# A change to a kernel

A Trainium2 kernel in raw Bass. Each change is traced through the code before it is run; then its result is given, and at the end why.

## The inputs

From the reference program:

~~~python
D_MODEL = 1024
BATCH = 1
SEQ = 256
DEPTH = 2
N_MIXERS = 4
N_PER_MIXER = tuple((DEPTH - m + N_MIXERS - 1) // N_MIXERS for m in range(N_MIXERS))
PLE_DIM = 256
ROPE_THETA = 10000.0
EPS = 1e-6
Q_BLOCK = 128
D_FF = (-((-8 * D_MODEL) // 3) + 255) // 256 * 256
GLA_HEADS = 4
GLA_DK = D_MODEL // 2
GLA_DV = D_MODEL
GLA_HK = GLA_DK // GLA_HEADS
GLA_HV = GLA_DV // GLA_HEADS
GLA_RANK = 16
GLA_TAU = 16.0
GLA_CHUNK = 64
GLA_IN = 2 * GLA_DK + 2 * GLA_DV + 2 * GLA_RANK
DIFF_HEAD_DIM = 64
DIFF_HEADS = D_MODEL // (2 * DIFF_HEAD_DIM)
DIFF_IN = 3 * D_MODEL
SSD_D_INNER = 2 * D_MODEL
SSD_HEAD_DIM = 64
SSD_HEADS = SSD_D_INNER // SSD_HEAD_DIM
SSD_GROUPS = 8
SSD_STATE = 128
SSD_CONV = 5
SSD_CHUNK = 128
SSD_CONV_DIM = SSD_D_INNER + 2 * SSD_GROUPS * SSD_STATE
SSD_IN = SSD_D_INNER + SSD_CONV_DIM + 2 * SSD_HEADS
DIL_PAIRS = ((128, 1), (512, 4), (2048, 16))
DIL_GROUPS = len(DIL_PAIRS)
DIL_HEADS = 16
DIL_HEAD_DIM = 64
DIL_WIDTH = DIL_HEADS * DIL_HEAD_DIM
def setup_inputs(seed=0):
    out = dict(first_inputs(seed))
    for name, value in second_inputs(seed + 1).items():
        if name != "x":
            out[name + "_2"] = value
    return out
def setup_inputs(seed=0):
    import zlib
    import numpy as np
    out = dict(_drawn_inputs(seed))
    spreads = {}
    factors = {'ple_norm': 4.369,
     'gla_b_gate_f': 8.0,
     'gla_b_gate_b': 8.0,
     'diff_lam_q1': 4.683,
     'diff_lam_k1': 6.922,
     'diff_lam_q2': 3.745,
     'diff_lam_k2': 6.36,
     'norm_g_2': 4.069,
     'q_norm_g_2': 8.0,
     'k_norm_g_2': 8.0}
    for name, (base, spread) in spreads.items():
        noise = np.random.default_rng([zlib.crc32(name.encode()), seed]).standard_normal(out[name].shape)
        drawn = base * np.exp(spread * noise) if base else spread * noise
        out[name] = jnp.asarray(drawn.astype(out[name].dtype))
    for name, factor in factors.items():
        out[name] = (out[name] * factor).astype(out[name].dtype)
    return out
~~~

## The kernel

This version passes the check below. Parts that the changes do not touch are left out, as marked.

~~~python
import math
from contextlib import ExitStack
import numpy as np
import concourse.bass as bass
from concourse import mybir
from concourse.alu_op_type import AluOpType as ALU
F32 = mybir.dt.float32
F32R = mybir.dt.float32r
U32 = mybir.dt.uint32
ACT = mybir.ActivationFunctionType
AXX = mybir.AxisListType.X
P = 128
SEQ, D = 256, 1024
TT = SEQ // P
KT = D // P
NW = 512
EPS = 1e-6
FF = (-((-8 * D) // 3) + 255) // 256 * 256
FKT = FF // P
FT = FF // 256
PLE = 256
HALF = D // 2
GLA_H, GLA_HK, GLA_HV, GLA_C, GLA_R = 4, 128, 256, 64, 16
GLA_K = GLA_H * GLA_HK
DF_H, DF_HD = 8, 64
LAMBDA_INIT = 0.8 - 0.6 * math.exp(-0.3)
MB_H, MB_HD = 16, 64
CONV_K = 3
IN, OUT = KT // 2, [KT // 4] * 4
LAYER = [IN] * FT + [FKT // 2] * 2 + [IN, 1] * 2
TILES = [1] + [IN] * 6 + [IN] * 2 + LAYER
GLA_IN, GLA_OUT, FFN_IN0 = 0, 7, 9
# ... lines 33 to 41 stand in the diff
TILES += [IN] * 8 + [IN] * 2
CV_OUT = CV_IN + 8
MB_IN = CV_OUT + 2
TILES += [IN] * 8 + OUT
MB_OUT = MB_IN + 8
END = [0]
for _n in TILES:
# ... lines 49 to 51 left out
AHEAD = 6
def plan(first, tiles, steps):
    base = END[first]
    found = [(base + u, 1, n, step, arg) for u, row in steps.items() for n, (step, arg) in enumerate(row)]
# ... lines 56 to 67 stand in the diff
    _steps.setdefault(_u, []).append(_step)
MB_PLAN = plan(MB_IN, 8, _steps)
MB_QK = (0, 1, 3, 4)
C_NORM, C_GLA, C_DF, C_QG, C_KG, C_CONV, N_COLS = 0, 64, 66, 67, 68, 69, 69 + KT * CONV_K
K_ID, K_TRI, K_MASK, K_COS, K_SIN, K_DIST, N_CONST = 0, 128, 384, 640, 768, 896, 896 + 384
R_GQ, R_GK, R_LAM, N_ROWS = 0, 128, 256, 512
T_BANKS = (4, 5, 6, 7)
class Count:
    def __init__(self, sem):
        self.sem, self.value, self.turn, self.rate = sem, {}, None, {}
    def up(self, name, by=1):
        self.value[name] = self.value.get(name, 0) + by
        return self.value[name]
    def wait(self, eng, name, value):
        if self.turn is not None:
            eng.wait_ge(self.sem(name), self.turn * self.rate[name] + value)
        elif value > 0:
            eng.wait_ge(self.sem(name), value)
    def enter(self, turn, rate):
        self.turn, self.rate, self.before = turn, rate, dict(self.value)
# ... lines 88 to 93 left out
def build(nc, stream, x, p, cols_d, rows_d, consts_d, wgate_d, out):
    ctx = ExitStack()
    with ctx:
        def sb(name, shape, dt=F32, scope=ctx):
            return scope.enter_context(nc.sbuf_tensor(name, shape, dt))
        sems = {}
        def sem(name):
            if name not in sems:
                sems[name] = ctx.enter_context(nc.semaphore(name))
            return sems[name]
        bank = [ctx.enter_context(nc.psum_tensor(f"bank{b}", [P, NW], F32)) for b in range(8)]
# ... lines 105 to 108 left out
        X = (sb("x_hi", [P, KT, SEQ], F32R), sb("x_lo", [P, KT, SEQ], F32R))
        Y = (sb("y_hi", [P, KT, SEQ], F32R), sb("y_lo", [P, KT, SEQ], F32R))
        PT = (sb("p_hi", [P, 2, SEQ], F32R), sb("p_lo", [P, 2, SEQ], F32R))
        p_tok = sb("p_tok", [P, 2, TT, PLE])
        cols = sb("cols", [P, N_COLS])
# ... lines 114 to 119 left out
        neg_half = sb("neg_half", [P, 16])
        rstd_q = sb("rstd_q", [P, TT])
        ident = consts[:, K_ID:K_ID + P]
# ... lines 123 to 127 left out
        qkT = sb("gla_qkT", [P, 2, GLA_H * SEQ], scope=s)
# ... lines 129 to 152 left out
        sig = sb("ple_gate", [P, TT, NW], scope=s)
        gated = sb("ple_gated", [P, TT, NW], scope=s)
        s.close()
# ... lines 156 to 173 stand in the diff
        cu = sb("cv_u", [P, 2, SEQ + CONV_K - 1], scope=s)
        cc = sb("cv_c", [P, 4, SEQ], scope=s)
        s.close()
        s = phase()
        mtok = sb("mb_tok", [P, 2, TT, NW], scope=s)
        msq = sb("mb_sq", [P, TT, NW], scope=s)
# ... lines 180 to 183 left out
        mss = sb("mb_ss", [P, 3, TT * 8], scope=s)
# ... lines 185 to 193 left out
        def layer(n):
            return (FFN_IN0, FFN_OUT0, PLE0) if n == 0 else (FFN_IN1, FFN_OUT1, PLE1)
        @block.sync
        def _(sp):
# ... lines 198 to 212 left out
            for half in range(2):
                sp.wait_ge(sem("h_new"), 28 + 2 * (half + 1))
                sp.dma_start(out.rearrange("(t p) d -> p t d", p=P)[:, :, half * HALF:(half + 1) * HALF],
                             h[:, :, half * HALF:(half + 1) * HALF]).then_inc(sem("out_done"), 16)
            sp.wait_ge(sem("out_done"), 32)
# ... lines 218 to 232 stand in the diff
                    .then_inc(sem("pool_step"), 1)
                c.wait(pool, "pool_step", c.up("pool_step"))
                power(ms[:, j, 0, :], ms[:, j, 1, :], rstd[:, j, :], TT, 1.0 / D).then_inc(sem("rstd"), 1)
            nc.gpsimd.memset(neg_half[:, :], -0.5).then_inc(sem("pool_step"), 1)
            c.wait(pool, "pool_step", c.up("pool_step"))
            row_norm(0)
            pool.wait_ge(sem("rstd"), 1)
            nc.gpsimd.tensor_scalar(rstd_q[:, :], rstd[:, 0, :], GLA_HK ** -0.5, None, ALU.mult)\
                .then_inc(sem("rstd_q"), 1)
            pool.wait_ge(sem("gla_sq"), TT * GLA_H)
# ... lines 243 to 255 stand in the diff
                pool.wait_ge(sem("mb_ss"), TT * (t + 1))
                power(mss[:, 0, :], mss[:, 1, :], mss[:, 2, :], TT * 8, 1.0 / MB_HD).then_inc(sem("mb_rstd"), 1)
        @block.scalar
        def _(act):
            c = Count(sem)
            pos = [0]
            A = nc.scalar.activation
            def split_to(end):
                for u in range(pos[0], min(end, UNITS)):
                    c.wait(act, f"raw{u % RAW}", 16 * (u // RAW + 1))
                    if u >= RING:
                        c.wait(act, "w_used", u - RING + 1)
                    w = 256 if u == 0 else 2 * NW
                    A(whi[:, u % RING, 0:w], raw[:, u % RAW, 0:w], ACT.Copy).then_inc(sem("w_hi"), 1)
                pos[0] = max(pos[0], min(end, UNITS))
            def lhs_hi(dst, gain, banks):
                for b in banks:
                    c.wait(act, "lhs_filled", c.up("lhs_filled"))
                    kt = 2 * (b - T_BANKS[0])
                    for k in range(2):
                        scale = 1.0 if gain is None else gain(kt + k)
                        last = A(dst[0][:, kt + k, :], bank[b][:, k * SEQ:(k + 1) * SEQ], ACT.Copy, scale=scale)
# ... lines 278 to 283 stand in the diff
                for t in range(TT):
                    c.wait(act, "stats", c.value.get("stats", 0))
                    A(junk[:, :], h[:, t, half * HALF:(half + 1) * HALF], ACT.Square,
                      accum_out=stats[:, j, half, t:t + 1]).then_inc(sem("stats"), 1)
                    c.up("stats")
            def next_lhs(j, dst, tile):
# ... lines 290 to 296 left out
            def evacuate(tile, j, dst, width, signal, func=ACT.Copy, scale=None):
                split_to(END[tile + 1] + AHEAD)
                act.wait_ge(sem("rstd"), j + 1)
                c.wait(act, "w_used", END[tile + 1])
                for t in range(TT):
                    A(dst(t), bank[2 * (tile % 2) + t][:, 0:width], func,
                      scale=(scale if scale is not None else rstd[:, j, :])[:, t:t + 1]).then_inc(sem(signal), 1)
# ... lines 304 to 335 left out
            for g in range(4):
                act.wait_ge(sem("gla_kDt_filled"), g + 1)
                A(kDt[:, g // 2, g % 2, :], bank[T_BANKS[g]][:, :], ACT.Copy).then_inc(sem("gla_kDt"), 1)
            evacuate(GLA_IN + 6, 0, lambda t: gr[:, t, NW:2 * NW], NW, "gla_in", func=ACT.Silu)
            for g in range(4):
                act.wait_ge(sem("gla_head"), 2 * (g // 2) + 2)
                for k in range(2):
                    c.wait(act, "gla_sq", c.value.get("gla_sq", 0))
                    hd = 2 * (g // 2) + k
                    A(junk[:, 0:GLA_HV], bank[2 * (g % 2) + g // 2][:, k * GLA_HV:(k + 1) * GLA_HV], ACT.Square,
                      accum_out=oss[:, 0, (g % 2) * GLA_H + hd:(g % 2) * GLA_H + hd + 1]).then_inc(sem("gla_sq"), 1)
                    c.up("gla_sq")
            lhs_hi(Y, lambda kt: cols[:, C_GLA + kt % 2:C_GLA + kt % 2 + 1], T_BANKS)
# ... lines 349 to 355 stand in the diff
                    for k in range(TT):
                        A(sg[:, (t - tin) % 2, k, :], bank[2 * (t % 2) + k][:, 0:256], ACT.Silu,
                          scale=rstd[:, j, k:k + 1]).then_inc(sem("ffn_silu"), 1)
# ... lines 359 to 383 left out
                for half in range(2):
# ... lines 385 to 392 left out
                    if half == 0:
                        split_to(END[t + 2] + 2 + AHEAD)
                        lhs_hi(Y if src is X else X, norm_gain(j + 1), (4, 5))
                        squares(j + 1, 0)
                split_to(END[tple + 4] + 1 + AHEAD)
# ... lines 398 to 458 stand in the diff
                c.wait(act, "w_used", END[t + 1])
                for k in range(TT):
                    A(cact[:, (t - CV_IN) % 2, k, 0, :], bank[2 * (t % 2) + k][:, 2 * P:3 * P], ACT.Copy,
                      scale=rstd[:, 6, k:k + 1])
                    A(cact[:, (t - CV_IN) % 2, k, 1, :], bank[2 * (t % 2) + k][:, 3 * P:4 * P], ACT.Silu,
                      scale=rstd[:, 6, k:k + 1]).then_inc(sem("cv_act"), 1)
# ... lines 465 to 483 left out
                        act.wait_ge(sem("mb_ss"), TT * m)
                    act.wait_ge(sem("mb_in"), TT * (t + 1))
                    for k in range(TT):
                        A(msq[:, k, :], mtok[:, m % 2, k, :], ACT.Square).then_inc(sem("mb_sq"), 1)
# ... lines 488 to 526 left out
        def _(dve):
# ... lines 528 to 530 left out
            def split_to(end):
                for u in range(pos[0], min(end, UNITS)):
                    c.wait(dve, "w_hi", u + 1)
                    w = 256 if u == 0 else 2 * NW
                    V.tensor_tensor(wlo[:, u % RING, 0:w], raw[:, u % RAW, 0:w],
                                    whi[:, u % RING, 0:w].bitcast(F32), ALU.subtract).then_inc(sem("w_lo"), 1)
                pos[0] = max(pos[0], min(end, UNITS))
# ... lines 538 to 544 left out
                            .then_inc(sem("lhs"), 1)
# ... lines 546 to 550 left out
                    last.then_inc(sem("lhs"), 1)
            def norm_gain(j):
                return lambda kt: cols[:, C_NORM + j * KT + kt:C_NORM + j * KT + kt + 1]
            def residual(tile, half):
                split_to(END[tile + 1] + AHEAD - 2)
                c.wait(dve, "w_used", END[tile + 1])
                for t in range(TT):
                    V.tensor_tensor(h[:, t, half * HALF:(half + 1) * HALF], h[:, t, half * HALF:(half + 1) * HALF],
                                    bank[2 * (tile % 2) + t][:, :], ALU.add).then_inc(sem("h_new"), 1)
            def mixer_out(tile, j, dst):
                residual(tile, 0)
                split_to(END[tile + 1] + 2 + AHEAD)
# ... lines 563 to 568 stand in the diff
            V.memset(zT[32:33, :], 1.0).then_inc(sem("gla_ones"), 1)
            split_to(END[2] + AHEAD)
            dve.wait_ge(sem("gla_zT_filled"), 1)
            V.tensor_copy(zT[0:32, :], bank[4][0:32, 0:SEQ]).then_inc(sem("gla_zT"), 1)
            split_to(END[3] + AHEAD)
            for g in range(4):
                dve.wait_ge(sem("gla_ln"), g + 1)
                V.scalar_tensor_tensor(la[:, g % 2, (g // 2) * GLA_K:(g // 2 + 1) * GLA_K], bank[T_BANKS[g]][:, :],
                                       0.0, gtmp[:, g, :], ALU.min, ALU.subtract).then_inc(sem("gla_la"), 1)
# ... lines 578 to 641 left out
                def product(t):
                    split_to(END[t + 1] + AHEAD)
                    for k in range(TT):
                        c.wait(dve, "ffn_silu", c.up("ffn_silu"))
                        V.scalar_tensor_tensor(mid[:, (t - tin) % 2, k, :], bank[2 * (t % 2) + k][:, 256:512],
                                               rstd[:, j, k:k + 1], sg[:, (t - tin) % 2, k, :],
                                               ALU.mult, ALU.mult).then_inc(sem("ffn_mid"), 1)
# ... lines 649 to 692 left out
                                        gated[:, k, :], ALU.add).then_inc(sem("h_new"), 1)
# ... lines 694 to 700 left out
            for w in range(2):
                for m in range(2):
# ... lines 703 to 707 left out
                    V.tensor_tensor(rot[:, w, 1, :, lo + HD2:hi], sin[:, :, HD2:DF_HD],
                                    g[:, 0:HD2].unsqueeze(1).to_broadcast([P, TT, HD2]), ALU.mult)\
                        .then_inc(sem("df_rot"), 1)
            lrow = rows[:, R_LAM:R_LAM + 4 * DF_HD].rearrange("p (a b e) -> p a b e", a=2, b=2)
            V.tensor_tensor(do[:, 0, 0:2 * DF_HD].rearrange("p (a e) -> p a e", a=2),
                            lrow[:, :, 0, :], lrow[:, :, 1, :], ALU.mult).then_inc(sem("df_lam"), 1)
# ... lines 714 to 720 stand in the diff
                                    AXX, ALU.add).then_inc(sem(sig_ss), 1)
            def head_unit(t, tok, ss, sig_rstd, signal):
                dve.wait_ge(sem(sig_rstd), t + 1)
                for k in range(TT):
# ... lines 725 to 743 stand in the diff
                                                   sn[:, m, u, :].unsqueeze(1).to_broadcast([P, 4, HD2]), ALU.mult)
                    last.then_inc(sem("df_swap"), 1)
                    dve.wait_ge(sem("df_swap"), TT * t + k + 1)
# ... lines 747 to 806 stand in the diff
                split_to(END[t + 1] + AHEAD)
                for k in range(TT):
                    c.wait(dve, "cv_act", c.up("cv_act"))
                    for m in range(2):
                        src = bank[2 * (t % 2) + k][:, (1 - m) * P:(2 - m) * P]
# ... lines 812 to 821 left out
                def step(ins):
                    ins.then_inc(sem("cv_step"), 1)
                    c.wait(dve, "cv_step", c.up("cv_step"))
# ... lines 825 to 878 left out
            def mb_y(g):
                dve.wait_ge(sem("mb_o"), 2 * (g + 1))
                dve.wait_ge(sem("mb_in"), TT * (7 + g))
                V.tensor_tensor(mz[:, :, g * NW:(g + 1) * NW], mz[:, :, g * NW:(g + 1) * NW],
                                mo[:, :, g * NW:(g + 1) * NW], ALU.mult).then_inc(sem("mb_y"), 1)
# ... lines 884 to 890 stand in the diff
                    mb_max(arg)
                elif step == "av" and arg % 4 == 3:
                    mb_o(arg)
# ... lines 894 to 901 left out
        def _(pe):
            c = Count(sem)
            T = nc.tensor
            free = {}
            def claim(b):
                if b in free:
                    c.wait(pe, *free[b])
            def product(tile, lhs, signal, kt0=0, need=None, hooks=(), width=NW, by=1, beside=None, part=None):
                pair = 2 * (tile % 2)
                hooks = dict(hooks)
                n = TILES[tile]
                for k in range(n):
                    if beside is not None:
                        beside(END[tile] + k)
                    if k in hooks:
                        hooks[k]()
# ... lines 918 to 925 stand in the diff
                    for t in range(TT):
                        for kk in range(each):
                            kt = kt0 + 2 * k + kk
# ... lines 929 to 938 left out
            def lhs_T(src, banks):
                need = []
                for b in banks:
                    claim(b)
                    for k in range(2):
                        for t in range(TT):
                            kt = 2 * (b - T_BANKS[0]) + k
# ... lines 946 to 949 left out
                    need.append(free[b])
                return need
# ... lines 952 to 962 stand in the diff
                product(tile + 1, lhs, signal, hooks=[(2, lambda: got.extend(h_T(0, version)))])
                return got
            pe.wait_ge(sem("consts_in"), 16)
            pe.wait_ge(sem("x_in"), 16)
            need = lhs_T(h, T_BANKS)
# ... lines 968 to 1137 left out
                c.up("h_new", 4)
                return half1
            half = ffn(0, X, got)
# ... lines 1141 to 1205 stand in the diff
                claim(b)
                for m in range(2):
                    for tt in range(TT):
# ... lines 1209 to 1292 left out
def _units(w, tiles):
    k = w.shape[0]
    return np.concatenate([w[:, t].reshape(k // 256, 2, P, NW).transpose(0, 2, 1, 3).reshape(k // 256, P, 2 * NW)
                           for t in tiles])
def _plain(n):
    return [slice(t, t + NW) for t in range(0, n, NW)]
def _ordered(width, *tiles):
    return [slice(t * width, (t + 1) * width) for t in tiles]
def _parts(w):
    return np.concatenate([_units(w[k:k + HALF], _plain(D)) for k in (0, HALF)])
# ... lines 1303 to 1309 left out
    up = same & (i[:, None] <= i[None, :])
    down = same & (i[:, None] >= i[None, :])
    strict = same & (i[:, None] > i[None, :])
    half = DF_HD // 2
# ... lines 1314 to 1322 left out
def kernel(**inputs):
# ... lines 1324 to 1330 left out
    def layer(n):
        gate, proj = _units(a["ple_w_gate"][n], _plain(D)), _units(a["ple_w_proj"][n], _plain(D))
        return [_units(a["ffn_w_in"][n], _grouped(2 * FF, 2, 256)), _units(a["ffn_w_out"][n], _plain(D)),
# ... lines 1334 to 1340 stand in the diff
             a["ple_norm"][1], a["norm_g_2"][0], a["norm_g_2"][1]]
    cols = np.concatenate(
        [g.reshape(-1, P).T for g in norms + [a["gla_g_out"][0], a["diff_g_sub"][0]]]
# ... lines 1344 to 1360 left out
~~~

## The check

Each version is built for the chip and then run in the instruction-level simulator with its race detector on. The run must end, and the outputs must be finite and agree with the reference within bounds. A version can fail by a data race, a semaphore race, a deadlock, NaN or inf, wrong values, a read of memory that it has not written, or a refusal by the build. The simulator fills memory that was never written with NaN and refuses most reads of bytes that still belong to an earlier tile.

## Change 1, to the kernel above

~~~diff
--- before.py
+++ after.py
@@ -33,9 +33,9 @@
 FFN_OUT0 = FFN_IN0 + FT
 PLE0 = FFN_OUT0 + 2
 DF_IN = PLE0 + 4
-TILES += [IN] * 6 + [IN] * 2 + LAYER
+TILES += [IN] * 6 + OUT + LAYER
 DF_OUT = DF_IN + 6
-FFN_IN1 = DF_OUT + 2
+FFN_IN1 = DF_OUT + 4
 FFN_OUT1 = FFN_IN1 + FT
 PLE1 = FFN_OUT1 + 2
 CV_IN = PLE1 + 4
@@ -56,12 +56,32 @@
     found += [(END[first + t + 1], 2, 0, "tile", t) for t in range(tiles)]
     return [(u, step, arg) for u, _, _, step, arg in sorted(found, key=lambda x: x[:3])]
 _steps = {1: [("second", 0)]}
+for _n, _u in enumerate(((5, 6, 8), (8, 10, 13), (13, 15, 17))):
+    for _step, _at in zip(("sums", "rope", "qkT"), _u):
+        _steps.setdefault(_at, []).append((_step, _n))
+_steps.setdefault(21, []).extend([("av", _h) for _h in range(4)] + [("osq", 0)])
+_steps.setdefault(25, [])
+for _h in range(DF_H):
+    _u = 14 + _h if _h < 4 else 15 + _h
+    for _step, _at in (("scores", _u), ("soft", _u + 1), ("aT", _u + 2)):
+        _steps.setdefault(_at, []).append((_step, _h))
+for _u, _step in ((16, "rope"), (18, "sums"), (18, "qkT")):
+    _steps[_u].append((_step, 3))
+_steps.setdefault(22, []).append(("osums", 0))
+_steps.setdefault(23, []).append(("norm", 0))
+_steps.setdefault(24, []).append(("half", 0))
+_steps[25].extend([("av", _h) for _h in range(4, DF_H)] + [("osq", 1)])
+_steps.setdefault(26, []).append(("osums", 1))
+_steps.setdefault(27, []).append(("norm", 1))
+_steps.setdefault(28, []).append(("half", 1))
+DF_PLAN = plan(DF_IN, 6, _steps)
+_steps = {1: [("second", 0)]}
 for _h in range(MB_H):
     _u = 12 + _h if _h < 8 else 16 + _h
     _pT = _u + (3 if _h < 12 else 2)
     for _step, _at in (("scores", _u), ("exp", _u + 1), ("pT", _pT), ("av", _pT + (2 if _h < 14 else 1))):
         _steps.setdefault(_at, []).append((_step, _h))
-for _n, _u in enumerate(((4, 6, 7), (8, 10, 11), (17, 19, 20), (20, 22, 23))):
+for _n, _u in enumerate(((4, 6, 8), (8, 10, 12), (17, 19, 20), (20, 22, 23))):
     for _step, _at in zip(("sums", "unit", "qkT"), _u):
         _steps.setdefault(_at, []).append((_step, _n))
 for _u, _step in ((29, ("z", 0)), (31, ("half", 0)), (34, ("z", 1)), (35, ("half", 1))):
@@ -156,18 +176,18 @@
         s = phase()
         dtok = sb("df_tok", [P, 2, TT, NW], scope=s)
         dsq = sb("df_sq", [P, TT, NW], scope=s)
-        dm2 = sb("df_m2", [P, TT, NW], scope=s)
+        dp = sb("df_p", [P, 2, 2, TT, SEQ], scope=s)
+        daT = sb("df_aT", [P, 4, NW], scope=s)
+        dm2 = sb("df_m2", [P, NW], scope=s)
         dT = sb("df_qkT", [P, 2, DF_H, SEQ], scope=s)
         dv = sb("df_v", [P, TT, D], scope=s)
         do = sb("df_o", [P, TT, D], scope=s)
         rot = sb("df_rot", [P, 2, 2, TT, P], scope=s)
         dss = sb("df_ss", [P, 3, TT * 8], scope=s)
-        dstat = sb("df_stat", [P, 2, 16], scope=s)
+        dqr = sb("df_q_rstd", [P, 2, TT * 8], scope=s)
+        dstat = sb("df_stat", [P, DF_H, 16], scope=s)
         lam = sb("df_lam", [P, 8], scope=s)
         s.close()
-        dp = dtok[:, :, :, :].rearrange("p a t n -> p (a t n)").rearrange("p (b c q k) -> p b c q k", b=2, c=2, q=TT)
-        da = dsq[:, :, :].rearrange("p b (q k) -> p b q k", q=TT)
-        daT = dm2
         s = phase()
         cact = sb("cv_act", [P, 2, TT, 2, P], scope=s)
         cprod = sb("cv_prod", [P, 2, TT, 2, P], scope=s)
@@ -218,15 +238,12 @@
         @block.gpsimd
         def _(pool):
             c = Count(sem)
-            def power(src, mean, dst, n, scale, gain=None):
-                nc.gpsimd.tensor_scalar(mean, src, scale, EPS, ALU.mult, ALU.add).then_inc(sem("pool_step"), 1)
+            def step(ins):
+                ins.then_inc(sem("pool_step"), 1)
                 c.wait(pool, "pool_step", c.up("pool_step"))
-                last = nc.gpsimd.tensor_tensor(dst, mean, neg_half[:, 0:n], ALU.pow)
-                if gain is not None:
-                    last.then_inc(sem("pool_step"), 1)
-                    c.wait(pool, "pool_step", c.up("pool_step"))
-                    last = nc.gpsimd.tensor_scalar(dst, dst, gain, None, ALU.mult)
-                return last
+            def power(src, mean, dst, n, scale, eps=EPS):
+                step(nc.gpsimd.tensor_scalar(mean, src, scale, eps, ALU.mult, ALU.add))
+                return nc.gpsimd.tensor_tensor(dst, mean, neg_half[:, 0:n], ALU.pow)
             def row_norm(j):
                 pool.wait_ge(sem("stats"), 4 * (j + 1))
                 nc.gpsimd.tensor_tensor(ms[:, j, 0, :], stats[:, j, 0, :], stats[:, j, 1, :], ALU.add)\
@@ -243,13 +260,25 @@
             power(oss[:, 0, :], oss[:, 1, :], oss[:, 2, :], TT * GLA_H, 1.0 / GLA_HV).then_inc(sem("gla_rstd"), 1)
             for j in (1, 2, 3):
                 row_norm(j)
-            for t in range(4):
-                pool.wait_ge(sem("df_ss"), TT * (t + 1))
-                power(dss[:, 0, :], dss[:, 1, :], dss[:, 2, :], TT * 8, 1.0 / DF_HD).then_inc(sem("df_rstd"), 1)
+            for m in range(4):
+                pool.wait_ge(sem("df_ss"), TT * (m + 1))
+                dst, by = (dqr[:, m // 3, :], DF_HD ** 0.5) if m in (0, 3) else (dss[:, 2, :], 1.0)
+                power(dss[:, 0, :], dss[:, 1, :], dst, TT * 8, by * by / DF_HD, by * by * EPS)\
+                    .then_inc(sem("df_rstd"), 1)
             for g in range(2):
+                r0 = dstat[:, 4 * g:4 * g + 4, 12:14].rearrange("p a q -> p q a")
+                view = [dss[:, n, 0:8].rearrange("p (q a) -> p q a", q=TT) for n in range(3)]
+                pool.wait_ge(sem("df_recip"), 2 * 4 * (g + 1))
+                if g == 0:
+                    pool.wait_ge(sem("df_rstd"), 4)
+                else:
+                    pool.wait_ge(sem("df_y"), 1)
+                step(nc.gpsimd.tensor_tensor(view[1], r0, r0, ALU.mult))
                 pool.wait_ge(sem("df_oss"), TT * (g + 1))
-                power(dss[:, 0, 0:8], dss[:, 1, 0:8], dss[:, 2, 0:8], 8, 1.0 / (2 * DF_HD), 1.0 - LAMBDA_INIT)\
-                    .then_inc(sem("df_orstd"), 1)
+                step(nc.gpsimd.tensor_tensor(view[0], view[0], view[1], ALU.mult))
+                by = 1.0 / (1.0 - LAMBDA_INIT)
+                step(power(dss[:, 0, 0:8], dss[:, 1, 0:8], dss[:, 2, 0:8], 8, by * by / (2 * DF_HD), by * by * EPS))
+                nc.gpsimd.tensor_tensor(view[2], view[2], r0, ALU.mult).then_inc(sem("df_orstd"), 1)
             for j in (4, 5, 6, 7):
                 row_norm(j)
             for t in range(4):
@@ -278,6 +307,13 @@
                     last.then_inc(sem("lhs_hi"), 1)
             def norm_gain(j):
                 return lambda kt: cols[:, C_NORM + j * KT + kt:C_NORM + j * KT + kt + 1]
+            def mixer_lhs(j, dst, out):
+                split_to(END[out + 4] - 1 + AHEAD + 1)
+                lhs_hi(dst, norm_gain(j), (4, 5))
+                squares(j, 0)
+                split_to(END[out + 4] + 1 + AHEAD)
+                lhs_hi(dst, norm_gain(j), (6, 7))
+                squares(j, 1)
             def squares(j, half):
                 if j:
                     act.wait_ge(sem("h_new"), 4 * (j - 1) + 2 * (half + 1))
@@ -349,7 +385,10 @@
             def ffn(n, src):
                 tin, tout, tple = layer(n)
                 j = 3 * n + 1
-                next_lhs(j, src, tin - 2)
+                if n == 0:
+                    next_lhs(j, src, tin - 2)
+                else:
+                    mixer_lhs(j, src, tin - 4)
                 def tile(t):
                     split_to(END[t + 1] + AHEAD)
                     c.wait(act, "w_used", END[t + 1])
@@ -398,61 +437,68 @@
                 lhs_hi(Y if src is X else X, norm_gain(j + 1), (6, 7))
                 squares(j + 1, 1)
             ffn(0, X)
-            for t in range(6):
-                dst = (lambda k, t=t: dtok[:, t % 2, k, :]) if t < 4 else \
-                    (lambda k, t=t: dv[:, k, (t - 4) * NW:(t - 3) * NW])
-                split_to(END[DF_IN + t] + 1 + AHEAD)
-                if 2 <= t < 4:
+            def df_tile(t):
+                if t >= 4:
+                    evacuate(DF_IN + t, 3, lambda k: dv[:, k, (t - 4) * NW:(t - 3) * NW], NW, "df_in")
+                    return
+                if t >= 2:
                     act.wait_ge(sem("df_T_filled"), 2 * (t - 1))
-                if t >= 2:
-                    for b in range(2):
-                        g = 2 * (t - 2) + b
-                        act.wait_ge(sem("df_T_filled"), g + 1)
-                        hd = 4 * ((t - 2) % 2) + 2 * b
-                        A(dT[:, (t - 2) // 2, hd:hd + 2, :],
-                          bank[T_BANKS[g % 4]][:, :].rearrange("p (a s) -> p a s", a=2), ACT.Copy)\
-                            .then_inc(sem("df_T"), 1)
-                evacuate(DF_IN + t, 3, dst, NW, "df_in")
-                if t < 4:
-                    if t:
-                        act.wait_ge(sem("df_ss"), TT * t)
-                    act.wait_ge(sem("df_in"), TT * (t + 1))
-                    for k in range(TT):
-                        A(dsq[:, k, :], dtok[:, t % 2, k, :], ACT.Square).then_inc(sem("df_sq"), 1)
+                evacuate(DF_IN + t, 3, lambda k: dtok[:, t % 2, k, :], NW, "df_in")
+                if t:
+                    act.wait_ge(sem("df_ss"), TT * t)
+                act.wait_ge(sem("df_in"), TT * (t + 1))
+                for k in range(TT):
+                    A(dsq[:, k, :], dtok[:, t % 2, k, :], ACT.Square).then_inc(sem("df_sq"), 1)
+            def df_qkT(t):
+                for b in range(2):
+                    act.wait_ge(sem("df_T_filled"), 2 * t + b + 1)
+                    hd = 4 * (t // 2) + 2 * b
+                    A(dT[:, (0, 1, 1, 0)[t], hd:hd + 2, :], bank[6 + b][:, :].rearrange("p (a s) -> p a s", a=2),
+                      ACT.Copy).then_inc(sem("df_T"), 1)
             def df_exp(hd):
-                act.wait_ge(sem("df_max"), 3 * (hd + 1))
                 if hd >= 2:
-                    act.wait_ge(sem("df_a"), 2 * (hd - 1))
+                    act.wait_ge(sem("df_aT_filled"), hd - 1)
                 for m in range(2):
+                    act.wait_ge(sem("df_max"), 4 * hd + 2 * (m + 1))
                     for q in range(TT):
-                        A(dp[:, hd % 2, m, q, :], bank[T_BANKS[2 * (hd % 2) + m]][:, q * SEQ:(q + 1) * SEQ], ACT.Exp,
-                          scale=DF_HD ** -0.5, bias=dstat[:, hd % 2, 4 + 2 * m + q:5 + 2 * m + q],
-                          accum_out=dstat[:, hd % 2, 8 + 2 * m + q:9 + 2 * m + q]).then_inc(sem("df_exp"), 1)
+                        col = q * 8 + 2 * (hd % 4) + m
+                        A(dp[:, hd % 2, m, q, :], bank[4 + m][:, q * SEQ:(q + 1) * SEQ], ACT.Exp,
+                          scale=dqr[:, hd // 4, col:col + 1], bias=dstat[:, hd, 4 + 2 * m + q:5 + 2 * m + q],
+                          accum_out=dstat[:, hd, 8 + 2 * m + q:9 + 2 * m + q]).then_inc(sem("df_exp"), 1)
             def df_copy(hd):
                 act.wait_ge(sem("df_aT_filled"), hd + 1)
-                if hd >= 2:
-                    act.wait_ge(sem("df_av"), hd - 1)
-                A(daT[:, hd % 2, :], bank[hd % 2][:, :], ACT.Copy).then_inc(sem("df_aT"), 1)
-            act.wait_ge(sem("df_lam"), 2)
-            A(lam[:, 2:4], lam[:, 0:2], ACT.Exp).then_inc(sem("df_lamexp"), 1)
-            df_exp(0)
-            for hd in range(DF_H):
-                if hd + 1 < DF_H:
-                    df_exp(hd + 1)
-                df_copy(hd)
-                if hd % 4 == 3:
-                    act.wait_ge(sem("df_av"), hd + 1)
-                    g = hd // 4
-                    for q in range(TT):
-                        A(do[:, q, g * NW:(g + 1) * NW], bank[2 + q][:, :], ACT.Copy).then_inc(sem("df_o"), 1)
-            for g in range(2):
-                act.wait_ge(sem("df_a"), 2 * DF_H)
-                act.wait_ge(sem("df_o"), TT * (g + 1))
+                if hd >= 4:
+                    act.wait_ge(sem("df_av"), hd - 3)
+                A(daT[:, hd % 4, :], bank[6][:, :], ACT.Copy).then_inc(sem("df_aT"), 1)
+            def df_out(hd):
+                act.wait_ge(sem("df_av"), hd + 1)
+                A(do[:, :, (hd - 1) * P:(hd + 1) * P], bank[7 - hd // 2 % 2][:, :].rearrange("p (q n) -> p q n", q=TT),
+                  ACT.Copy).then_inc(sem("df_o"), 1)
+            def df_osq(g):
+                act.wait_ge(sem("df_ss"), TT * 4)
+                act.wait_ge(sem("df_o"), 2 * (g + 1))
                 if g:
                     act.wait_ge(sem("df_oss"), TT * g)
                 for q in range(TT):
                     A(dsq[:, q, :], do[:, q, g * NW:(g + 1) * NW], ACT.Square).then_inc(sem("df_osq"), 1)
-            lhs_hi(X, lambda kt: cols[:, C_DF:C_DF + 1], T_BANKS)
+            act.wait_ge(sem("df_lam"), 2)
+            A(lam[:, 2:4], lam[:, 0:2], ACT.Exp).then_inc(sem("df_lamexp"), 1)
+            for u, step, arg in DF_PLAN:
+                split_to(u + AHEAD + 1)
+                if step == "tile":
+                    df_tile(arg)
+                elif step == "qkT":
+                    df_qkT(arg)
+                elif step == "scores":
+                    df_exp(arg)
+                elif step == "aT":
+                    df_copy(arg)
+                elif step == "av" and arg % 2 == 1:
+                    df_out(arg)
+                elif step == "osq":
+                    df_osq(arg)
+                elif step == "half":
+                    lhs_hi(X, lambda kt: cols[:, C_DF:C_DF + 1], (4, 5) if arg == 0 else (6, 7))
             ffn(1, Y)
             def conv_tile(t):
                 split_to(END[t + 1] + AHEAD)
@@ -563,6 +609,13 @@
                 lhs_lo(dst, norm_gain(j), (4, 5))
                 residual(tile + 1, 1)
                 split_to(END[tile + 2] + 1 + AHEAD)
+                lhs_lo(dst, norm_gain(j), (6, 7))
+            def parts_out(out, j, dst):
+                residual(out + 2, 0)
+                split_to(END[out + 4] - 1 + AHEAD)
+                lhs_lo(dst, norm_gain(j), (4, 5))
+                residual(out + 3, 1)
+                split_to(END[out + 4] + 1 + AHEAD)
                 lhs_lo(dst, norm_gain(j), (6, 7))
             dve.wait_ge(sem("cols_in"), 16)
             lhs_lo(X, norm_gain(0), T_BANKS)
@@ -714,7 +767,9 @@
             dve.wait_ge(sem("df_lam"), 1)
             V.tensor_reduce(lam[:, 0:2], do[:, 0, 0:2 * DF_HD].rearrange("p (a e) -> p a e", a=2), AXX, ALU.add)\
                 .then_inc(sem("df_lam"), 1)
-            def head_sums(t, sq, ss, sig_sq, sig_ss):
+            def head_sums(t, sq, ss, sig_sq, sig_ss, sig_rstd):
+                if t:
+                    dve.wait_ge(sem(sig_rstd), t)
                 dve.wait_ge(sem(sig_sq), TT * (t + 1))
                 for k in range(TT):
                     V.tensor_reduce(ss[:, 0, k * 8:(k + 1) * 8], sq[:, k, :].rearrange("p (a e) -> p a e", a=8),
@@ -725,19 +780,19 @@
                     x3 = tok[:, t % 2, k, :].rearrange("p (a e) -> p a e", a=8)
                     V.tensor_tensor(x3, x3, ss[:, 2, k * 8:(k + 1) * 8].unsqueeze(2).to_broadcast([P, 8, NW // 8]),
                                     ALU.mult).then_inc(sem(signal), 1)
-            dve.wait_ge(sem("df_rot"), 4)
-            for t in range(4):
-                split_to(END[DF_IN + t + 1] + AHEAD)
-                head_sums(t, dsq, dss, "df_sq", "df_ss")
-                split_to(END[DF_IN + t + 1] + AHEAD + 1)
-                head_unit(t, dtok, dss, "df_rstd", "df_unit")
-                w = t // 2
+            def df_rope(t):
+                w = (0, 1, 1, 0)[t]
+                if w:
+                    head_unit(t, dtok, dss, "df_rstd", "df_unit")
+                else:
+                    dve.wait_ge(sem("df_sq"), TT * (t + 1))
                 for k in range(TT):
                     xt = dtok[:, t % 2, k, :]
                     x4 = xt.rearrange("p (a u e) -> p a u e", a=8, u=2)
-                    m4 = dm2[:, k, :].rearrange("p (a u e) -> p a u e", a=8, u=2)
+                    m4 = dm2[:, :].rearrange("p (a u e) -> p a u e", a=8, u=2)
                     sn = rot[:, w, 1, k, :].rearrange("p (m u e) -> p m u e", m=2, u=2)
-                    dve.wait_ge(sem("df_unit"), TT * t + k + 1)
+                    if w:
+                        dve.wait_ge(sem("df_unit"), TT * (t - 1) + k + 1)
                     for u in range(2):
                         for m in range(2):
                             last = V.tensor_tensor(m4[:, m:8:2, u, :], x4[:, m:8:2, 1 - u, :],
@@ -747,60 +802,71 @@
                     V.tensor_tensor(xt.rearrange("p (a e) -> p a e", a=4), xt.rearrange("p (a e) -> p a e", a=4),
                                     rot[:, w, 0, k, :].unsqueeze(1).to_broadcast([P, 4, P]), ALU.mult)\
                         .then_inc(sem("df_cos"), 1)
-                for k in range(TT):
                     dve.wait_ge(sem("df_cos"), TT * t + k + 1)
-                    V.tensor_tensor(dtok[:, t % 2, k, :], dtok[:, t % 2, k, :], dm2[:, k, :], ALU.add)\
-                        .then_inc(sem("df_rope"), 1)
-            split_to(END[DF_IN + 6] + AHEAD - 2)
-            dve.wait_ge(sem("df_lamexp"), 1)
-            V.tensor_tensor(lam[:, 4:5], lam[:, 3:4], lam[:, 2:3], ALU.subtract).then_inc(sem("df_lam"), 1)
-            dve.wait_ge(sem("df_lam"), 3)
-            V.tensor_scalar(lam[:, 5:6], lam[:, 4:5], LAMBDA_INIT, None, ALU.subtract).then_inc(sem("df_lam"), 1)
-            dve.wait_ge(sem("df_lam"), 4)
+                    V.tensor_tensor(xt, xt, dm2[:, :], ALU.add).then_inc(sem("df_rope"), 1)
+                    dve.wait_ge(sem("df_rope"), TT * t + k + 1)
+            def df_lambda():
+                dve.wait_ge(sem("df_lamexp"), 1)
+                V.tensor_tensor(lam[:, 4:5], lam[:, 3:4], lam[:, 2:3], ALU.subtract).then_inc(sem("df_lam"), 1)
+                dve.wait_ge(sem("df_lam"), 3)
+                V.tensor_scalar(lam[:, 5:6], lam[:, 4:5], LAMBDA_INIT, None, ALU.subtract).then_inc(sem("df_lam"), 1)
+                dve.wait_ge(sem("df_lam"), 4)
             def df_max(hd):
-                stt = dstat[:, hd % 2, :]
-                if hd >= 2:
-                    dve.wait_ge(sem("df_recip"), 2 * (hd - 1))
+                stt = dstat[:, hd, :]
+                factors = dqr[:, hd // 4, :].rearrange("p (q a m) -> p q a m", q=TT, a=4)
+                if hd % 4 == 0:
+                    dve.wait_ge(sem("df_rstd"), (1, 4)[hd // 4])
                 for m in range(2):
                     dve.wait_ge(sem("df_scores"), 2 * hd + m + 1)
-                    V.tensor_reduce(stt[:, 2 * m:2 * m + 2],
-                                    bank[T_BANKS[2 * (hd % 2) + m]][:, :].rearrange("p (q k) -> p q k", q=TT),
+                    V.tensor_reduce(stt[:, 2 * m:2 * m + 2], bank[4 + m][:, :].rearrange("p (q k) -> p q k", q=TT),
                                     AXX, ALU.max).then_inc(sem("df_max"), 1)
-                dve.wait_ge(sem("df_max"), 3 * hd + 2)
-                V.tensor_scalar(stt[:, 4:8], stt[:, 0:4], -DF_HD ** -0.5, None, ALU.mult).then_inc(sem("df_max"), 1)
-            def df_a(hd):
-                stt = dstat[:, hd % 2, :]
+                    dve.wait_ge(sem("df_max"), 4 * hd + 2 * m + 1)
+                    V.scalar_tensor_tensor(stt[:, 4 + 2 * m:6 + 2 * m], stt[:, 2 * m:2 * m + 2], -1.0,
+                                           factors[:, :, hd % 4, m], ALU.mult, ALU.mult).then_inc(sem("df_max"), 1)
+            def df_soft(hd):
+                stt = dstat[:, hd, :]
                 dve.wait_ge(sem("df_exp"), 4 * (hd + 1))
                 V.reciprocal(stt[:, 12:16], stt[:, 8:12]).then_inc(sem("df_recip"), 1)
                 dve.wait_ge(sem("df_recip"), 2 * hd + 1)
-                V.tensor_scalar(stt[:, 0:2], stt[:, 14:16], lam[:, 5:6], None, ALU.mult).then_inc(sem("df_recip"), 1)
+                V.scalar_tensor_tensor(stt[:, 0:2], stt[:, 14:16], lam[:, 5:6], stt[:, 8:10], ALU.mult, ALU.mult)\
+                    .then_inc(sem("df_recip"), 1)
                 dve.wait_ge(sem("df_recip"), 2 * hd + 2)
                 for q in range(TT):
-                    V.tensor_scalar(dp[:, hd % 2, 1, q, :], dp[:, hd % 2, 1, q, :], stt[:, q:q + 1], None, ALU.mult)\
-                        .then_inc(sem("df_p1"), 1)
-                if hd >= 2:
-                    dve.wait_ge(sem("df_aT_filled"), hd - 1)
-                for q in range(TT):
-                    dve.wait_ge(sem("df_p1"), TT * hd + q + 1)
-                    V.scalar_tensor_tensor(da[:, hd % 2, q, :], dp[:, hd % 2, 0, q, :], stt[:, 12 + q:13 + q],
-                                           dp[:, hd % 2, 1, q, :], ALU.mult, ALU.add).then_inc(sem("df_a"), 1)
-            df_max(0)
-            for hd in range(DF_H):
-                if hd + 1 < DF_H:
-                    df_max(hd + 1)
-                df_a(hd)
-            for g in range(2):
+                    V.scalar_tensor_tensor(dp[:, hd % 2, 0, q, :], dp[:, hd % 2, 1, q, :], stt[:, q:q + 1],
+                                           dp[:, hd % 2, 0, q, :], ALU.mult, ALU.add).then_inc(sem("df_a"), 1)
+            def df_osums(g):
                 dve.wait_ge(sem("df_osq"), TT * (g + 1))
+                dve.wait_ge(sem("df_rstd"), 4)
+                if g:
+                    dve.wait_ge(sem("df_orstd"), g)
                 for q in range(TT):
                     V.tensor_reduce(dss[:, 0, q * 4:(q + 1) * 4], dsq[:, q, :].rearrange("p (a e) -> p a e", a=4),
                                     AXX, ALU.add).then_inc(sem("df_oss"), 1)
+            def df_y(g):
                 dve.wait_ge(sem("df_orstd"), g + 1)
-                for q in range(TT):
-                    o3 = do[:, q, g * NW:(g + 1) * NW].rearrange("p (a e) -> p a e", a=4)
-                    V.tensor_tensor(o3, o3, dss[:, 2, q * 4:(q + 1) * 4].unsqueeze(2).to_broadcast([P, 4, P]),
-                                    ALU.mult).then_inc(sem("df_y"), 1)
-            lhs_lo(X, lambda kt: cols[:, C_DF:C_DF + 1], T_BANKS)
-            mixer_out(DF_OUT, 4, Y)
+                o4 = do[:, :, g * NW:(g + 1) * NW].rearrange("p q (a e) -> p q a e", a=4)
+                f4 = dss[:, 2, 0:8].rearrange("p (q a) -> p q a", q=TT)
+                V.tensor_tensor(o4, o4, f4.unsqueeze(3).to_broadcast([P, TT, 4, P]), ALU.mult)\
+                    .then_inc(sem("df_y"), 1)
+            dve.wait_ge(sem("df_rot"), 4)
+            df_lambda()
+            for u, step, arg in DF_PLAN:
+                split_to(u + AHEAD)
+                if step == "sums":
+                    head_sums(arg, dsq, dss, "df_sq", "df_ss", "df_rstd")
+                elif step == "rope":
+                    df_rope(arg)
+                elif step == "scores":
+                    df_max(arg)
+                elif step == "soft":
+                    df_soft(arg)
+                elif step == "osums":
+                    df_osums(arg)
+                elif step == "norm":
+                    df_y(arg)
+                elif step == "half":
+                    lhs_lo(X, lambda kt: cols[:, C_DF:C_DF + 1], (4, 5) if arg == 0 else (6, 7))
+            parts_out(DF_OUT, 4, Y)
             ffn(1, Y)
             V.memset(cu[:, :, 0:CONV_K - 1], 0.0).then_inc(sem("cv_pad"), 1)
             def conv_product(t):
@@ -884,7 +950,7 @@
             for u, step, arg in MB_PLAN:
                 split_to(u + AHEAD)
                 if step == "sums":
-                    head_sums(arg, msq, mss, "mb_sq", "mb_ss")
+                    head_sums(arg, msq, mss, "mb_sq", "mb_ss", "mb_rstd")
                 elif step == "unit":
                     head_unit(arg, mtok, mss, "mb_rstd", "mb_unit")
                 elif step == "scores":
@@ -918,8 +984,8 @@
                     if k == 0 and part != 1:
                         claim(pair)
                         claim(pair + 1)
-                    if need is not None and need[k] is not None:
-                        c.wait(pe, *need[k])
+                    if need is not None and need[kt0 // 2 + k] is not None:
+                        c.wait(pe, *need[kt0 // 2 + k])
                     u = END[tile] + k
                     c.wait(pe, "w_lo", u + 1)
                     each = 2 if width == NW else KT
@@ -952,11 +1018,14 @@
             def h_T(half, version):
                 pe.wait_ge(sem("h_new"), 4 * (version - 1) + 2 * (half + 1))
                 return lhs_T(h, (4, 5) if half == 0 else (6, 7))
-            def parts(tile, lhs, need, beside):
+            def parts(tile, lhs, need, beside, version=None):
+                got = []
                 for part in range(2):
                     for t in range(2):
+                        hooks = [(1, lambda: got.extend(h_T(0, version)))] if version and part == t == 1 else ()
                         product(tile + 2 * part + t, lhs, "h_new" if part else None, kt0=4 * part, part=part,
-                                need=need[2 * part:] if t == 0 else None, beside=beside)
+                                need=need if t == 0 else None, beside=beside, hooks=hooks)
+                return got
             def chained(tile, lhs, signal, version, need=None, hooks=()):
                 got = []
                 product(tile, lhs, signal, need=need, hooks=hooks)
@@ -1141,65 +1210,70 @@
             def df_T(t):
                 pe.wait_ge(sem("df_rope"), TT * (t + 1))
                 for b in range(2):
-                    g = 2 * t + b
-                    claim(T_BANKS[g % 4])
+                    claim(6 + b)
                     for k in range(2):
                         for tt in range(TT):
-                            last = T.transpose(bank[T_BANKS[g % 4]][:, k * SEQ + tt * P:k * SEQ + (tt + 1) * P],
+                            last = T.transpose(bank[6 + b][:, k * SEQ + tt * P:k * SEQ + (tt + 1) * P],
                                                dtok[:, t % 2, tt, (2 * b + k) * P:(2 * b + k + 1) * P], ident)
                     last.then_inc(sem("df_T_filled"), 1)
-                    free[T_BANKS[g % 4]] = ("df_T", g + 1)
-            more = list(half) + [None, None]
-            def df_second():
-                more[2:4] = h_T(1, 3)
-            product(DF_IN, Y, "df_in", need=more, hooks=[(1, df_second)])
-            product(DF_IN + 1, Y, "df_in")
-            for t in range(2, 6):
-                product(DF_IN + t, Y, "df_in", hooks=[(1, lambda t=t: df_T(t - 2))])
+                    free[6 + b] = ("df_T", 2 * t + b + 1)
             def df_scores(hd):
+                if hd % 4 == 0:
+                    pe.wait_ge(sem("df_T"), 4 * (hd // 4 + 1))
                 for m in range(2):
-                    b = T_BANKS[2 * (hd % 2) + m]
-                    claim(b)
+                    claim(4 + m)
                     r = slice(m * DF_HD, (m + 1) * DF_HD)
                     for q in range(TT):
-                        last = T.matmul(bank[b][:, q * SEQ:(q + 1) * SEQ], dT[r, 0, hd, q * P:(q + 1) * P],
+                        last = T.matmul(bank[4 + m][:, q * SEQ:(q + 1) * SEQ], dT[r, 0, hd, q * P:(q + 1) * P],
                                         dT[r, 1, hd, :], start=True, stop=True)
                     last.then_inc(sem("df_scores"), 1)
-                    free[b] = ("df_exp", 4 * hd + 2 * (m + 1))
+                    free[4 + m] = ("df_exp", 4 * hd + 2 * (m + 1))
             def df_aT(hd):
                 pe.wait_ge(sem("df_a"), TT * (hd + 1))
-                claim(hd % 2)
+                claim(6)
                 for k in range(TT):
                     for q in range(TT):
-                        last = T.transpose(bank[hd % 2][:, k * SEQ + q * P:k * SEQ + (q + 1) * P],
-                                           da[:, hd % 2, q, k * P:(k + 1) * P], ident)
+                        last = T.transpose(bank[6][:, k * SEQ + q * P:k * SEQ + (q + 1) * P],
+                                           dp[:, hd % 2, 0, q, k * P:(k + 1) * P], ident)
                 last.then_inc(sem("df_aT_filled"), 1)
-                free[hd % 2] = ("df_aT", hd + 1)
+                free[6] = ("df_aT", hd + 1)
             def df_av(hd):
                 pe.wait_ge(sem("df_aT"), hd + 1)
+                b = 7 - hd // 2 % 2
+                if hd % 4 == 0:
+                    pe.wait_ge(sem("df_in"), TT * (5 + hd // 4))
+                if hd % 2 == 0:
+                    claim(b)
                 for q in range(TT):
-                    if hd % 4 == 0:
-                        claim(2 + q)
                     for k in range(TT):
-                        last = T.matmul(bank[2 + q][:, (hd % 4) * P:(hd % 4 + 1) * P],
-                                        daT[:, hd % 2, k * SEQ + q * P:k * SEQ + (q + 1) * P],
+                        last = T.matmul(bank[b][:, q * SEQ + (hd % 2) * P:q * SEQ + (hd % 2 + 1) * P],
+                                        daT[:, hd % 4, k * SEQ + q * P:k * SEQ + (q + 1) * P],
                                         dv[:, k, hd * P:(hd + 1) * P], start=k == 0, stop=k == TT - 1)
-                    if hd % 4 == 3:
-                        free[2 + q] = ("df_o", TT * (hd // 4) + q + 1)
                 last.then_inc(sem("df_av"), 1)
-            pe.wait_ge(sem("df_T"), 8)
-            pe.wait_ge(sem("df_in"), 12)
-            df_scores(0)
-            df_scores(1)
-            for hd in range(DF_H):
-                df_aT(hd)
-                if hd + 2 < DF_H:
-                    df_scores(hd + 2)
-                df_av(hd)
-            pe.wait_ge(sem("df_y"), 4)
-            need = lhs_T(do, T_BANKS)
-            got = chained(DF_OUT, X, "h_new", 4, need=need)
-            half = ffn(1, Y, got)
+                if hd % 2 == 1:
+                    free[b] = ("df_o", hd // 2 + 1)
+            df_half0, df_halves = list(half) + [None, None], [None] * 4
+            def df_beside(u):
+                for at, step, arg in DF_PLAN:
+                    if at != u:
+                        continue
+                    if step == "second":
+                        df_half0[2:4] = h_T(1, 3)
+                    elif step == "qkT":
+                        df_T(arg)
+                    elif step == "scores":
+                        df_scores(arg)
+                    elif step == "aT":
+                        df_aT(arg)
+                    elif step == "av":
+                        df_av(arg)
+                    elif step == "half":
+                        pe.wait_ge(sem("df_y"), arg + 1)
+                        df_halves[2 * arg:2 * arg + 2] = lhs_T(do, (4, 5) if arg == 0 else (6, 7))
+            product(DF_IN, Y, "df_in", need=df_half0, beside=df_beside)
+            for t in range(1, 6):
+                product(DF_IN + t, Y, "df_in", beside=df_beside)
+            half = ffn(1, Y, parts(DF_OUT, X, df_halves, df_beside, 4))
             def cv_T(t):
                 b = T_BANKS[(t - CV_IN) % 2]
                 c.wait(pe, "cv_prod", TT * (t - CV_IN + 1))
@@ -1334,7 +1408,7 @@
                 gate[:KT // 2], proj[:1], gate[KT // 2:], proj[1:]]
     stream = np.concatenate(
         [first, _units(gla, _plain(3 * D)), _units(a["gla_w_out"][0], _plain(D))] + layer(0)
-        + [_units(a["diff_w_in"][0], _plain(3 * D)), _units(a["diff_w_out"][0], _plain(D))] + layer(1)
+        + [_units(a["diff_w_in"][0], _ordered(NW, 0, 2, 3, 1, 4, 5)), _parts(a["diff_w_out"][0])] + layer(1)
         + [_units(a["conv_w_in_2"][0], _grouped(4 * D, 4, P)), _units(a["conv_w_out_2"][0], _plain(D)),
            _units(a["attn_w_in_2"][0], _ordered(NW, 0, 2, 4, 1, 3, 5, 6, 7)), _parts(a["attn_w_out_2"][0])])
     norms = [a["norm_mix"][0], a["norm_ffn"][0], a["ple_norm"][0], a["norm_mix"][1], a["norm_ffn"][1],
~~~

### Trace

1. Hunks in order.
 - The tile table gives DF_OUT four 2-unit tiles, and `FFN_IN1 = DF_OUT + 4`.
 - A DF step table and `DF_PLAN` are added. In the MB table the first two rows change from `(4, 6, 7), (8, 10, 11)` to `(4, 6, 8), (8, 10, 12)`.
 - Buffers: `dp` and `daT` (4 slots) become their own; `dm2` is halved; `dqr` is new; `dstat` is per head.
 - Pool: `step`, `power` with eps, q rstd into `dqr`, r0 correction of the output norm.
 - ACT: `mixer_lhs`, and the DF phase driven by the plan; banks 4,5 for the scores, 6,7 for qkT, aT and av.
 - DVE: `parts_out`, `head_sums` with an extra wait (MB too), plan-driven DF.
 - PE: `need[kt0 // 2 + k]`, a hook in `parts`, plan-driven DF.
 - Host: tile order 0,2,3,1,4,5 and `_parts`.

2. Tile table. FT = 11, so FFN_IN0 = 9, PLE0 = 22, DF_IN = 26, DF_OUT = 32, FFN_IN1 = 36. DF units relative to END[26]: inputs 0..23, outputs 24..31. Stream order q0,k0,k1,q1,v0,v1 matches `w = (0, 1, 1, 0)[t]` and `hd = 4 * (t // 2) + 2 * b`. `_parts` yields 2 units x 2 tiles x 2 halves, as OUT says.

3. DF lists by unit, in insertion order: 8: qkT0, sums1. 13: qkT1, sums2. 14: scores0. 15: rope2, soft0, scores1. 16: aT0, soft1, scores2, rope3. 17: qkT2, aT1, soft2, scores3. 18: aT2, soft3, sums3, qkT3. 19: aT3, scores4. 21: av0..3, osq0, aT4, soft5, scores6. 24: aT7, half0. 25: av4..7, osq1. Tiles follow steps at 4, 8, ..., 24.

4. Does PE stall in DF? `df_scores(0)` waits `df_T` 4, raised by qkT0 and qkT1 at 8 and 13, both earlier. `df_scores(4)` at 19 waits 8; qkT2 and qkT3 sit at 17 and 18. rope3 on DVE at 16 waits df_sq 8 from ACT's tile 3, which ACT reaches after df_copy(0) and df_exp(2). df_exp(2) needs scores2's df_max, earlier than rope3 on DVE. That chain advances.

5. Banks 6 and 7. At 17 `claim(6)` waits df_aT 1, then aT1 waits df_T 5. At 21 av0 claims 7 (df_T 8), av2 claims 6 (df_aT 4), aT4 claims 6 again (df_o 2, ACT's `df_out(3)`, ahead of aT4 on ACT). At 25 av4 waits df_in 12 from ACT's tile 5 at 24; av6 claims 6 (df_aT 8). Each is supplied. The av groups in a bank run one after another, so a later first_mm clears only bits of closed groups, and the data stays; the Trainium skill's PSUM page says the flag clears bits, not data.

6. Overwrites. `dp` slot: df_exp(hd) waits df_aT_filled hd-1, so head hd-2 is transposed. `daT`: df_copy(4) waits df_av 1. `dm2`: the wait on df_rope after each k protects the one slot. `dtok`: tile 3 waits df_T_filled 4. `dsq`: osq0 waits df_ss 8, osq1 df_oss 2. All hold.

7. Numbers. `dqr` = (64·mean + 64·eps)^-0.5 = rstd/8, the score scale; col q*8 + 2*(hd%4) + m matches the sums. df_max rises 4 per head, and ACT waits 4hd + 2(m+1). soft forms e0·(a0 − λa1); Pool multiplies the squares by r0² and the factor by r0, which restores the norm. GpSimd chains use `step` waits, so cores are ordered; g = 1 waits df_y 1 before reusing dss. `df_y` has three free dims per operand, which fits 3-D patterns.

8. The `need` change: half0 is filled in beside(24), half1 in beside(28), both before `need[kt0 // 2 + k]` is read at that unit, and the same list object is passed. The hook `h_T(0, 4)` waits h_new 14, supplied by `residual(out + 2, 0)`, whose tile has been issued. RING is not printed, so the extra unit of ACT split-ahead is not provable. SBUF grows about 14 KiB in this phase; the total cannot be formed.

9. The MB table. Its loop over heads runs first: for _h = 0, `_u = 12`, so `("scores", 0)` is appended to `_steps[12]` at index 0. Only afterwards does the row loop append. With the new `(8, 10, 12)`, `("qkT", 1)` lands in `_steps[12]` behind it. Earlier it was unit 11, ahead of scores0. Does the plan reorder them? `plan` sorts on `x[:3]` = (unit, 1, n) with n the position in the row, so scores0 (n = 0) precedes qkT1 (n = 1).

10. Does scores0 need qkT1? `_ordered(NW, 0, 2, 4, 1, 3, 5, 6, 7)` with `MB_QK = (0, 1, 3, 4)` makes n = 0 the tile q for heads 0..7 and n = 1 the tile k for heads 0..7. Head 0's scores multiply q by k, so they need the transposed k that qkT1 makes. The PE MB functions are largely left out; the DF counterpart waits for the copied transposes before scoring. If MB does likewise, PE at unit 12 holds at scores0 for ACT's copy of k. That copy waits for PE to fill the banks in qkT1, which stands behind scores0 in PE's in-order stream. Nothing else fills them, so PE never moves. Without such a wait, it would read unwritten transposes.

11. The other MB moves: qkT0 at 8 is before sums1 and before the reuse of mtok slot 0 by tile 2 at 12, harmless. The 17/19/20 and 20/22/23 rows precede scores8 at 24. The new `mb_rstd` wait t in `head_sums` is met by Pool's t-th power, earlier in order.

12. Weighing: the DF rewrite traces clean in what is printed. The MB plan now puts head 0's scores ahead of the k transposition in the same unit, on every schedule. The forecast is a hang, with PE waiting on a copy whose source it has yet to produce; a missing wait giving unwritten reads is the smaller alternative.

Verdict before the run: it deadlocks (chance of passing: 9 in 100).

### Result

The version deadlocked.

~~~text
DeadlockException: Deadlock detected!
simulate(): machine quiescent with 21 timeline(s) still parked — deadlock:
  core 0 I-1601: parked on SemWait { wait: SyncWait { sync_type: semaphore, id: 166, ant_name: Some("mb_T_filled"), wait_mode: sem_ge_imm, wait_value: Some(3), wait_reg: None }, receive_overhead_ns: 8 }
  core 0 I-221: parked on SemWait { wait: SyncWait { sync_type: semaphore, id: 125, ant_name: Some("mb_ss"), wait_mode: sem_ge_imm, wait_value: Some(6), wait_reg: None }, receive_overhead_ns: 35 }
  core 0 I-3330: parked on SemWait { wait: SyncWait { sync_type: semaphore, id: 202, ant_name: Some("mb_scores"), wait_mode: sem_ge_imm, wait_value: Some(1), wait_reg: None }, receive_overhead_ns: 7 }
[cut]
~~~

## Trying a fix

Steps 9 and 10 found this fault. `mb_T_filled` 3 is the first fill of qkT1, `mb_scores` 1 is head 0's, and `mb_ss` 6 is Pool's wait for the third tile. Unit 11 for qkT1 restores k before scores0; the 8 for qkT0 stays.

~~~diff
--- before.py
+++ after.py
@@ -82,5 +82,5 @@
     for _step, _at in (("scores", _u), ("exp", _u + 1), ("pT", _pT), ("av", _pT + (2 if _h < 14 else 1))):
         _steps.setdefault(_at, []).append((_step, _h))
-for _n, _u in enumerate(((4, 6, 8), (8, 10, 12), (17, 19, 20), (20, 22, 23))):
+for _n, _u in enumerate(((4, 6, 8), (8, 10, 11), (17, 19, 20), (20, 22, 23))):
     for _step, _at in zip(("sums", "unit", "qkT"), _u):
         _steps.setdefault(_at, []).append((_step, _n))
~~~

With qkT1 at 11, after its unit step at 10, PE fills the k transposes before it meets scores0 at 12, so ACT's copy is fed. The wait for a third fill shows that qkT0 at 8 was passed. The stop lay beyond the DF phase, so its waits released; its values remain uncompared, and later MB steps now run with the extra `mb_rstd` wait, which Pool meets in order. Wrong values are the main risk left. Chance of passing: 88 in 100.

The patched version passed the check.

The run confirms that putting `qkT` 1 ahead of head 0's scores cures the deadlock, and it compared the values that the forecast left open; the patched version was not run on a chip. The patch gives up only the one-unit delay of `qkT` 1. The 8 for `qkT` 0 and the DF rewrite stay, though no run tested either alone. That Pool is the waiter on `mb_ss` 6 is inferred: the message names no engine.

## Why change 1 failed

One engine's stream runs the steps in plan order, so a consumer's wait ahead of its own producer closes a cycle; the rule comes from the code. Before the change `(8, 10, 11)` protected these lines by putting the k transposes a unit ahead of the scores. The cycle needs nothing of the simulator, so the program would hang on a chip too (not run).

The trace in hindsight. Steps 9 and 10 decided it: the append order, the sort key and the need of head 0 for tile 1's transposes. One statement is false and one is loose. Step 11, the false one, has `mtok` slot 0 reused "by tile 2 at 12". By `MB_QK = (0, 1, 3, 4)` tile 2 is not a q or k tile, and the slot follows `m % 2`, so the next user of slot 0 is tile 3, whose plan entry is at unit 16. The verdict of harmless stands. Step 7 says "soft forms e0·(a0 − λa1)" and does not define e0. It holds only if e0 is the row sum of the first map's exponentials, `stt[:, 8:10]`, and not the exponentials themselves; Pool's r0 is the reciprocal of that sum.

Step 10 rested on PE's MB functions, which are left out, and inferred their wait from the DF ones; the deadlock supports it over the unwritten read. The patched version keeps the whole DF rewrite, which settles step 8's doubts on ring depth and space for this check.

To carry over. When a step in a shared unit-indexed plan is moved, list the target unit's steps in sort order and check that each step producing data still precedes its consumer on the engine that issues both. A move of one unit can suffice when the unit already holds a consumer.
